# A change to a kernel

A Trainium2 kernel in Tile. Each change is traced through the code before it is run; then its result is given, and at the end why.

## The inputs

From the reference program:

~~~python
D_MODEL = 1024
BATCH = 1
SEQ = 256
DEPTH = 2
CTX_LEN = 256
GRID_W = 64
HEAD_DIM = 64
ROPE_BASE = 10000.0
N_MOD = 9
FFN_DIM = 2816
A_HEADS = 4
A_VDIM = 2 * HEAD_DIM
B_HEADS = 4
B_KDIM = 64
B_VDIM = 128
GATE_RANK = 16
GATE_TAU = 16.0
GLA_CHUNK = 64
C_HEADS = 8
C_KV_HEADS = 2
WINDOW = 128
Q_BLOCK = 128
KEY_SPAN = Q_BLOCK + 2 * WINDOW
NEG_INF = -1e30
MIX_SIZES = (A_HEADS * 2 * HEAD_DIM, A_HEADS * 2 * HEAD_DIM, A_HEADS * A_VDIM,
             B_HEADS * B_KDIM, B_HEADS * B_KDIM, B_HEADS * B_VDIM, 2 * GATE_RANK, B_HEADS * B_VDIM,
             C_HEADS * HEAD_DIM, C_KV_HEADS * HEAD_DIM, C_KV_HEADS * HEAD_DIM, 3 * D_MODEL)
IN_COLS = sum(MIX_SIZES)
SPLITS = tuple(int(s) for s in np.cumsum(MIX_SIZES)[:-1])
kernel_name = 'hybrid_prefix_dit_block'
_first_inputs = setup_inputs
_narrow_inputs = setup_inputs
~~~

The reference program's inputs, by name, type and shape:

~~~text
x: float32 [1, 256, 1024]
c: float32 [1, 1024]
ctx: float32 [1, 256, 1024]
c_ctx: float32 [1024]
w_ada: float32 [2, 1024, 9216]
b_ada: float32 [2, 9216]
norm_g: float32 [2, 3, 1024]
w_ffn1_in: float32 [2, 1024, 5632]
w_ffn1_out: float32 [2, 2816, 1024]
w_ffn2_in: float32 [2, 1024, 5632]
w_ffn2_out: float32 [2, 2816, 1024]
w_mix_in: float32 [2, 1024, 6944]
diff_lambda: float32 [2, 4, 64]
diff_subln: float32 [2, 128]
gla_gate_w: float32 [2, 2, 16, 256]
gla_gate_b: float32 [2, 2, 256]
gla_norm: float32 [2, 128]
swa_sink: float32 [2, 8]
w_br_a: float32 [2, 512, 1024]
w_br_b: float32 [2, 512, 1024]
w_br_c: float32 [2, 512, 1024]
w_mix_out: float32 [2, 1024, 1024]
final_g: float32 [1024]
~~~

## The kernel

This version passes the check below. Parts that the changes do not touch are left out, as marked.

~~~python
import math
from collections import deque
from contextlib import ExitStack
import concourse.bass as bass
import concourse.tile as tile
from concourse import mybir
from concourse._compat import with_exitstack
F32 = mybir.dt.float32
F32R = mybir.dt.float32r
U32 = mybir.dt.uint32
ACTF = mybir.ActivationFunctionType
ALU = mybir.AluOpType
AX = mybir.AxisListType
D = 1024
KD = 8
T = 256
FFN = 2816
KF = FFN // 128
DEPTH = 2
EPS = 1e-6
AQ, AK, AV = 0, 512, 1024
BQ, BK, BV, GLOW, RR = 1536, 1792, 2048, 2560, 2592
CQ, CK = 3104, 3616
GATES = 3872
C_COS, C_SIN, C_TRI, C_WIN, C_ID = 0, 256, 512, 1024, 1280
C_COLS = 1408
N_STAGE, N_SPLIT = 4, 3
N_SLOT = 77
LAGS = (0, 2, 4, 5)
LAGS_C = (0, 2, 3)
WEIGHTS = (1.0, 1.0, 0.8, 2.0)
class Ring:
    def __init__(self, pool, n, prefix):
        self.pool, self.prefix, self.count = pool, prefix, 0
        self.free = deque(f"{prefix}{i}" for i in range(n))
        self.n = n
        self.low = n
        self.held = {}
    def get(self, dtype=F32, shape=(128, 512)):
        assert self.free, f"{self.prefix}: none left"
        tag = self.free.popleft()
        self.low = min(self.low, len(self.free))
        self.count += 1
        t = self.pool.tile(list(shape), dtype, name=f"{self.prefix}_t{self.count}", tag=tag, bufs=1)
        self.held[id(t)] = (t, tag)
        return t
    def put(self, *tiles):
        for t in tiles:
            self.free.append(self.held.pop(id(t))[1])
class Unit:
    def __init__(self, src, shape, parts, split=True):
        self.src, self.shape, self.parts, self.split = src, shape, parts, split
        self.raw = self.hi = self.lo = None
        self.turned = 0
        self.far = False
class Halves:
    def __init__(self, views):
        self.views = views
    def __getitem__(self, at):
        p, k, c = at
        return self.views[k // 2][p, k % 2, c]
def f32(ap):
    return ap.bitcast(F32)
@with_exitstack
def trunk_kernel(ctx: ExitStack, tc: tile.TileContext, a: dict, out: bass.AP, dbg=None):
    nc = tc.nc
    const = ctx.enter_context(tc.tile_pool(name="const", bufs=1))
    wp = ctx.enter_context(tc.tile_pool(name="w", bufs=1))
    sp = ctx.enter_context(tc.tile_pool(name="s", bufs=1))
    small = ctx.enter_context(tc.tile_pool(name="small", bufs=4))
    pp = ctx.enter_context(tc.tile_pool(name="pp", bufs=1, space=bass.MemoryType.PSUM))
    ctx.enter_context(tc.manual_schedule())
    S = Ring(sp, N_SLOT, "s")
    P = Ring(pp, 8, "p")
    def mm(o, l, r, start=True, stop=True):
        nc.tensor.matmul(o, l, r, start=start, stop=stop)
    def mm3(o, lh, ll, rh, rl, start, stop):
        mm(o, lh, rh, start, False)
        mm(o, lh, rl, False, False)
        mm(o, ll, rh, False, stop)
    def act(o, i, f, **kw):
        nc.scalar.activation(out=o, in_=i, func=f, **kw)
    def tt(o, x, y, op):
        nc.vector.tensor_tensor(out=o, in0=x, in1=y, op=op)
    def stt(o, x, s, y, op0, op1):
        nc.vector.scalar_tensor_tensor(out=o, in0=x, scalar=s, in1=y, op0=op0, op1=op1)
    def split(src, hi, lo):
        act(hi, src, ACTF.Copy)
        tt(lo, src, f32(hi), ALU.subtract)
    def col(v, name):
        t = const.tile([128, 1], F32, name=name)
        nc.vector.memset(t, v)
        return t
    kf = const.tile([128, C_COLS], F32, name="kf")
# ... lines 95 to 101 left out
    ones_d = const.tile([128, 128], F32, name="ones_d")
    nc.vector.memset(ones_d, 1.0 / D)
    sc = const.tile([128, KD, 32], F32, name="sc")
    nc.vector.memset(sc, 0.0)
    cols = [const.tile([128, 108], F32, name=f"cols{l}") for l in range(DEPTH)]
    mods = [const.tile([128, 9, KD, 2], F32, name=f"mods{l}") for l in range(DEPTH)]
    sink = const.tile([128, DEPTH, 8], F32, name="sink")
    lamb = const.tile([128, DEPTH], F32, name="lamb")
    NG, BADA, SUB, GN, FG = 0, 24, 96, 97, 98
# ... lines 111 to 115 left out
    def first_loads():
        cr = raw["c"] = S.get()
        nc.sync.dma_start(out=cr[0:8, 0:128], in_=a["c"].rearrange("o (k p) -> (o k) p", p=128))
        nc.scalar.dma_start(out=cr[8:16, 0:128], in_=a["c_ctx"].rearrange("(k p) -> k p", p=128))
        nc.scalar.dma_start(out=kf[:, C_ID:C_ID + 128], in_=a["k_f"][:, C_ID:C_ID + 128])
        for l in range(DEPTH):
            r = raw["rows", l] = S.get()
            nc.gpsimd.dma_start(out=r[24:96, 0:128], in_=a["b_ada"][l].rearrange("(k p) -> k p", p=128))
            nc.gpsimd.dma_start(out=r[0:24, 0:128], in_=a["norm_g"][l].rearrange("n (k p) -> (n k) p", p=128))
            nc.gpsimd.dma_start(out=r[96:97, 0:128], in_=a["diff_subln"][l:l + 1, :])
            nc.gpsimd.dma_start(out=r[97:98, 0:128], in_=a["gla_norm"][l:l + 1, :])
            nc.gpsimd.dma_start(out=r[98:106, 0:128], in_=a["final_g"].rearrange("(k p) -> k p", p=128))
    def token_loads():
        for half in range(2):
            for t in range(4):
                r = raw["t", half, t] = S.get()
                src = a["x"] if t < 2 else a["ctx"]
                nc.sync.dma_start(out=r, in_=src[0, (t % 2) * 128:(t % 2 + 1) * 128, half * 512:(half + 1) * 512])
    def opening():
        cr = raw.pop("c")
        ps = P.get()
        nc.tensor.transpose(ps[:, 0:16], cr[0:16, 0:128], ident[0:16, 0:16])
        act(sc[:, :, 0:1], ps[:, 0:8].rearrange("p (k o) -> p k o", o=1), ACTF.Silu)
        act(sc[:, :, 1:2], ps[:, 8:16].rearrange("p (k o) -> p k o", o=1), ACTF.Silu)
        P.put(ps)
        S.put(cr)
        exp_ln_tables()
    def params(l):
        r = raw.pop(("rows", l))
        ps = P.get()
        nc.tensor.transpose(ps[:, 0:106], r[0:106, 0:128], ident[0:106, 0:106])
        nc.vector.tensor_copy(out=cols[l][:, 0:106], in_=ps[:, 0:106])
        P.put(ps)
        S.put(r)
    def tokens(k):
        half, j = divmod(k, 4)
        ps = P.get()
        for t in range(4):
            nc.tensor.transpose(ps[:, t * 128:(t + 1) * 128], raw["t", half, t][:, j * 128:(j + 1) * 128], ident)
        xt[k] = S.get()
        if k % 2:
            nc.vector.tensor_copy(out=xt[k], in_=ps)
        else:
            act(xt[k], ps, ACTF.Copy)
        square(k, slice(0, 2 * T), ps)
        P.put(ps)
        if j == 3:
            S.put(*[raw.pop(("t", half, t)) for t in range(4)])
    def side_loads():
        nc.sync.dma_start(out=kf[:, 0:C_ID], in_=a["k_f"][:, 0:C_ID])
        for l in range(DEPTH):
            nc.sync.dma_start(out=sink[:, l, :], in_=a["swa_sink"][l:l + 1, :].to_broadcast([128, 8]))
            lp = S.get()
            nc.sync.dma_start(
                out=lp[:, 0:256],
                in_=a["diff_lambda"][l].rearrange("(o i) d -> o (i d)", o=1).to_broadcast([128, 256]),
            )
            v = lp[:, 0:256].rearrange("p (i m d) -> p i m d", i=2, m=2)
            pr = lp[:, 256:384].rearrange("p (i d) -> p i d", i=2)
            tt(pr, v[:, :, 0, :], v[:, :, 1, :], ALU.mult)
            s = small.tile([128, 2], F32, name="lam_s")
            nc.vector.tensor_reduce(out=s, in_=pr, axis=AX.X, op=ALU.add)
            e = small.tile([128, 2], F32, name="lam_e")
            act(e, s, ACTF.Exp)
            lam_init = 0.8 - 0.6 * math.exp(-0.3 * l)
            stt(lamb[:, l:l + 1], e[:, 1:2], lam_init, e[:, 0:1], ALU.subtract, ALU.subtract)
            S.put(lp)
    ada_ps = {}
    def ada_product(l, i, k, w, b0=0, nb=KD):
        if k == 0:
            ada_ps[l, i] = P.get()
        ps = ada_ps[l, i]
        for g in range(4):
            mm(
                ps[32 * g:32 * g + 32, 0:32 * nb].rearrange("p (b c) -> p b c", c=32),
                sc[:, k, :],
                w.rearrange("p (b g c) -> p b g c", g=4, c=32)[:, :, g, :],
                k == 0, k == KD - 1,
            )
        if k < KD - 1:
            return
        tr = S.get()
        nc.vector.transpose(out=tr[:, 0:32 * nb], in_=ps[:, 0:32 * nb])
        P.put(ps)
        m = mods[l][:, i, b0:b0 + nb]
        def wide(c0):
            c = cols[l][:, c0 + b0:c0 + b0 + nb]
            return c.rearrange("p (b o) -> p b o", o=1).to_broadcast([128, nb, 2])
        tt(m, tr[:, 0:32 * nb].rearrange("p (b r) -> p b r", r=32)[:, :, 0:2], wide(BADA + 8 * i), ALU.add)
        S.put(tr)
        if i % 3 == 1:
            stt(m, m, 1.0, wide(NG + 8 * (i // 3)), ALU.add, ALU.mult)
        elif i in (2, 8):
            nc.vector.tensor_scalar_mul(out=m, in0=m, scalar1=0.5)
    def ada_units(l, i):
        def part(k):
            return lambda u: ada_product(l, i, k, u.raw)
        return [
            Unit(a["w_ada"][l, 128 * k:128 * k + 128, D * i:D * i + D], (1, D), [part(k)], split=False)
            for k in range(KD)
        ]
    def first_ada(b0):
        w = {}
        def load_(i, k):
            w[i, k] = S.get()
            c0 = D * i + 128 * b0
            nc.sync.dma_start(out=w[i, k], in_=a["w_ada"][0, 128 * k:128 * k + 128, c0:c0 + 512])
        def product(i, k):
            ada_product(0, i, k, w[i, k], b0, 4)
            S.put(w.pop((i, k)))
        ik = [(i, k) for i in (1, 0) for k in range(KD)]
        return [lambda x=x: load_(*x) for x in ik], [lambda x=x: product(*x) for x in ik]
    def exp_ln_tables():
        nc.scalar.preload_act_table_set("natural_log_exp_and_others")
    def streams(n):
        return [(s, slice(T * s, T * s + T)) for s in range(n // T)]
    st = {}
    put_off = deque()
    def later(f, parts=1):
        put_off.append((n_part + parts, f))
    def square(m, c, x=None):
        x = x or xt[m]
        if m == 0:
            if c.start == 0:
                st["sq"] = S.get()
            act(st["sq"][:, c], x[:, c], ACTF.Square)
        else:
            sq = S.get()
            act(sq[:, c], x[:, c], ACTF.Square)
            tt(st["sq"][:, c], st["sq"][:, c], sq[:, c], ALU.add)
            S.put(sq)
    def rstd_of(ps, c, o, scale=1.0):
        act(o[:, c], ps[:, c], ACTF.Ln, bias=eps, scale=scale)
        act(o[:, c], o[:, c], ACTF.Exp, scale=-0.5)
    def scale_of(c):
        if c.start == 0:
            st["r"] = S.get()
        ps = P.get()
        mm(ps[:, c], ones_d, st["sq"][:, c])
        rstd_of(ps, c, st["r"])
        P.put(ps)
    def modulate(l, ni, ss, ks):
        todo = deque()
        def low():
            k, s, c, t = todo.popleft()
            stt(hl[k][:, c], t[:, c], mods[l][:, 3 * ni, k, s:s + 1], f32(hh[k][:, c]), ALU.add, ALU.subtract)
            S.put(t)
        for k, s in ((k, s) for k in ks for s in ss):
            c = slice(T * s, T * s + T)
            if s == 0:
                hh[k], hl[k] = S.get(F32R), S.get(F32R)
            t = S.get()
            stt(t[:, c], xt[k][:, c], mods[l][:, 3 * ni + 1, k, s:s + 1], st["r"][:, c], ALU.mult, ALU.mult)
            act(hh[k][:, c], t[:, c], ACTF.Identity, bias=mods[l][:, 3 * ni, k, s:s + 1])
            if todo:
                low()
            todo.append((k, s, c, t))
        low()
    def norm_over():
        S.put(st["r"], st["sq"])
    def norm(l, ni, s, n):
        scale_of(slice(T * s, T * s + T))
        modulate(l, ni, (s,), range(KD))
        if T * s + T == n:
            norm_over()
    def drop_h():
        for k in range(KD):
            S.put(hh[k], hl[k])
    def wblock(w, r0, nk, c0, nc_):
        return w[r0:r0 + 128 * nk, c0:c0 + nc_].rearrange("(k p) c -> p k c", p=128)
    def residual(l, i, m, c, ps):
        for s in range(c.start // T, c.stop // T):
            cs = slice(T * s, T * s + T)
            stt(xt[m][:, cs], ps[:, cs], mods[l][:, i, m, s:s + 1], xt[m][:, cs], ALU.mult, ALU.add)
    def fm_units(w, c0, width, n, done, rh=None, kd=KD, r0=0, by_stream=False, turned=0):
        rh = rh or (lambda k: (hh[k], hl[k]))
        box = {}
        units = []
        nm = (width + 127) // 128
        cols_ = [slice(0, T), slice(T, n)] if by_stream and n > T else [slice(0, n)]
        for k0 in range(0, kd, 4):
            nk = min(4, kd - k0)
            def part(m, c, k0=k0, nk=nk):
                def go(u):
                    if k0 == 0 and c.start == 0:
                        box[m] = P.get()
                    ps = box[m]
                    cs = slice(128 * m, min(128 * m + 128, width))
                    for k in range(nk):
                        h, lo = rh(k0 + k)
                        mm3(
                            ps[0:cs.stop - cs.start, c], u.hi[:, k, cs], u.lo[:, k, cs], h[:, c], lo[:, c],
                            k0 + k == 0, k0 + k == kd - 1,
                        )
                    def out_():
                        if by_stream == "twice":
                            done(m, ps, c)
                        elif c.stop == n:
                            done(m, ps, slice(0, n))
                        if c.stop == n:
                            P.put(ps)
                    return k0 + nk == kd and out_
                return go
            u = Unit(wblock(w, r0 + 128 * k0, nk, c0, width), (nk, width), [part(m, c) for c in cols_ for m in range(nm)])
            u.cost = nk * nm * n
            u.turned = turned
            units.append(u)
        return units
    def across(before, between, norm_of, after, n):
        seq = []
        if n == T:
            for u in after:
                u.far = True
            seq += before + between + [("split", after[0]), lambda: norm_of(0), ("split", after[1])]
            return seq + after
        def parts(us, s, then=None, at=1):
            for i, u in enumerate(us):
                if s == 0:
                    seq.append(("prep", u))
                h = len(u.parts) // 2
                seq.extend(("part", u, p) for p in u.parts[h * s:h * s + h])
                if then and i + 1 == at:
                    seq.append(then)
            return not us and then and seq.append(then)
        for u in after:
            u.far = True
        seq.extend(("split", u) for u in after[:2])
        parts(before, 0)
        parts(before, 1, lambda: norm_of(0), 1)
        seq.extend(("split", u) for u in after[2:])
        seq.extend(between)
        parts(after, 0, lambda: norm_of(1), 2)
        parts(after, 1)
        return seq
    def ffn(l, w_in, w_out, n, gi, after, by_stream=True):
        first, units, last = [], [], []
        bounds = [0, 12, KF]
        for p0, p1 in zip(bounds, bounds[1:]):
            gs = {}
            for b in range(p0, p1, 2):
                sil = {}
                def up(m, ps, c, sil=sil):
                    sil[m] = S.get()
                    act(sil[m][:, c], ps[:, c], ACTF.Silu)
                def gate(m, ps, c, b=b, sil=sil, gs=gs):
                    s = sil.pop(m)
                    tt(s[:, c], s[:, c], ps[:, c], ALU.mult)
                    gs[b + m] = (S.get(F32R), S.get(F32R))
                    split(s[:, c], gs[b + m][0][:, c], gs[b + m][1][:, c])
                    S.put(s)
                us = fm_units(w_in[l], 128 * b, 256, n, up, by_stream=by_stream and b == 0)
                us += fm_units(w_in[l], FFN + 128 * b, 256, n, gate, by_stream=by_stream and b == 0)
                if b == 0:
                    first = us
                else:
                    units += us
            if p1 == KF:
                units += [drop_h, exp_ln_tables]
            for cb in range(0, KD, 2):
                end = p1 == KF and cb == KD - 2
                def down(m, ps, c, cb=cb, done=p1 == KF):
                    residual(l, gi, cb + m, c, ps)
                    if done:
                        after(cb + m, c)
                us = fm_units(
                    w_out[l], 128 * cb, 256, n, down, rh=lambda k, gs=gs, p0=p0: gs[p0 + k], kd=p1 - p0, r0=128 * p0,
                    by_stream=end and "twice",
                )
                if end:
                    last = us
                else:
                    units += us
            def free(gs=gs):
                for t in gs.values():
                    S.put(*t)
            if p1 < KF:
                units.append(free)
        return first, units, last, free
    def mixer(l, n):
        w = a["w_mix_in"][l]
        lam_init = 0.8 - 0.6 * math.exp(-0.3 * l)
        subg = small.tile([128, 1], F32, name="subg")
        aq, ak, av = {}, {}, {}
        bq, bk, bv, bkt = {}, {}, {}, {}
        cq, ck, cv, rr = {}, {}, {}, {}
        glow = {}
        la, kd = {}, {}
        oh = {}
        def rope(ps, nq):
            q, r = S.get(), S.get()
            act(q[:, 0:nq], ps[:, 0:nq], ACTF.Copy)
            for g in range(0, 128, 64):
                act(r[g:g + 32, 0:T], ps[g + 32:g + 64, 0:T], ACTF.Copy)
            for g in range(0, 128, 64):
                nc.vector.tensor_copy(out=r[g + 32:g + 64, 0:T], in_=ps[g:g + 32, 0:T])
            nc.gpsimd.tensor_tensor(out=r[:, 0:T], in0=r[:, 0:T], in1=sin, op=ALU.mult)
            nc.gpsimd.tensor_tensor(out=q[:, 0:T], in0=q[:, 0:T], in1=cos, op=ALU.mult)
            nc.gpsimd.tensor_tensor(out=q[:, 0:T], in0=q[:, 0:T], in1=r[:, 0:T], op=ALU.add)
            S.put(r)
            return q
        def keep(dst, b, nq, made):
            def done(m, ps, c):
                q = rope(ps, nq)
                later(lambda: dst.update({b + m: made(q)}))
            return done
        def tm_units(c0, dst):
            box = {}
            units = []
            for k0 in range(0, KD, 2):
                def part(t, k0=k0):
                    def go(u):
                        if k0 == 0:
                            box[t] = P.get()
                        ps = box[t]
                        ts = slice(128 * t, 128 * t + 128)
                        for k in range(2):
                            mm3(ps, hh[k0 + k][:, ts], hl[k0 + k][:, ts], u.hi[:, k, :], u.lo[:, k, :],
                                k0 + k == 0, k0 + k == KD - 1)
                        def out_():
                            dst[t] = S.get()
                            act(dst[t], ps, ACTF.Copy)
                            P.put(ps)
                        return k0 + 2 == KD and out_
                    return go
                units.append(Unit(wblock(w, 128 * k0, 2, c0, 512), (2, 512), [part(t) for t in range(4)]))
                units[-1].cost = 8 * 512
            return units
        def twice(dst, b, nq):
            def done(m, ps, c):
                for i in range(2):
                    h = 2 * (b + m) + i
                    dst[h] = S.get()
                    act(dst[h][0:64, 0:nq], ps[64 * i:64 * i + 64, 0:nq], ACTF.Copy)
                    nc.vector.tensor_copy(out=dst[h][64:128, 0:nq], in_=ps[64 * i:64 * i + 64, 0:nq])
            return done
        def bk_done(m, ps, c):
            twice(bk, 0, 2 * T)(m, ps, c)
        def bk_tokens():
            for i in range(2):
                pt = P.get()
                for j in range(2):
                    for h in range(4):
                        nc.tensor.transpose(
                            pt[:, 256 * j + 64 * h:256 * j + 64 * h + 64],
                            bk[h][0:64, 128 * (2 * i + j):128 * (2 * i + j) + 128], ident[0:64, 0:64],
                        )
                bkt[i] = S.get()
                act(bkt[i], pt, ACTF.Copy)
                P.put(pt)
        def ckv_done(m, ps, c):
            if m == 0:
                q = rope(ps, 2 * T)
                def keys():
                    for kv in range(2):
                        home = slice(64 * kv, 64 * kv + 64)
                        kh, kl = ck[kv] = S.get(F32R), S.get(F32R)
                        for i in range(2):
                            act(kh[64 * i:64 * i + 64, :], q[home, :], ACTF.Copy)
                        for i in range(2):
                            tt(kl[64 * i:64 * i + 64, :], q[home, :], f32(kh[home, :]), ALU.subtract)
                    S.put(q)
                later(keys)
            else:
                v = S.get()
                act(v, ps, ACTF.Copy)
                def values():
                    pt = P.get()
                    for t in range(4):
                        nc.tensor.transpose(pt[:, 128 * t:128 * t + 128], v[:, 128 * t:128 * t + 128], ident)
                    S.put(v)
                    cv[0] = S.get()
                    act(cv[0], pt, ACTF.Copy)
                    P.put(pt)
                later(values)
        def gate_weights():
            g = glow["w"] = S.get()
            nc.gpsimd.memset(g[0:33, :], 0.0)
            v = g.rearrange("p (h d e) -> p h d e", h=4, d=2)
            for d in range(2):
                nc.gpsimd.dma_start(
                    out=v[16 * d:16 * d + 16, :, d, :], in_=a["gla_gate_w"][l, d].rearrange("r (h e) -> r h e", e=64))
                nc.gpsimd.dma_start(
                    out=v[32:33, :, d, :], in_=a["gla_gate_b"][l, d:d + 1].rearrange("o (h e) -> o h e", e=64))
        def glow_done(m, ps, c):
            glow[0] = S.get()
            act(glow[0][0:32, :], ps[0:32, :], ACTF.Copy)
            nc.vector.memset(glow[0][32:33, :], 1.0)
        def r_done(b):
            def done(m, ps, c):
                t = S.get()
                sigmoid(t, ps, n)
                rr[b + m] = S.get()
                tt(rr[b + m][:, 0:n], t[:, 0:n], ps[:, 0:n], ALU.mult)
                S.put(t)
            return done
        def sigmoid(o, ps, n):
            act(o[:, 0:n], ps[:, 0:n], ACTF.Exp, scale=-1.0)
            act(o[:, 0:n], o[:, 0:n], ACTF.Ln, bias=one)
            act(o[:, 0:n], o[:, 0:n], ACTF.Exp, scale=-1.0)
        def keys_of(s):
            return (0, 512) if s == 0 else (T, T)
        def transposed(p, nk):
            pt = P.get()
            for t in range(nk // 128):
                nc.tensor.transpose(pt[:, 128 * t:128 * t + 128], p[:, 128 * t:128 * t + 128], ident)
            S.put(p)
            o = S.get()
            act(o[:, 0:nk], pt[:, 0:nk], ACTF.Copy)
            P.put(pt)
            return o
        def head_norm(po, n, gcol, o, mul=None):
            sq = S.get()
            act(sq[:, 0:n], po[:, 0:n], ACTF.Square)
            return sq
        def halves(q):
            qs = [S.get(F32R) for _ in range(2)]
            for m in range(2):
                r, o = slice(64 * m, 64 * m + 64), slice(64 - 64 * m, 128 - 64 * m)
                act(qs[m][r, 0:n], q[r, 0:n], ACTF.Copy)
                tt(qs[m][o, 0:n], q[r, 0:n], f32(qs[m][r, 0:n]), ALU.subtract)
            S.put(q)
            return qs
        def doubled(k):
            kh, kl = [S.get(F32R) for _ in range(2)], S.get(F32R)
            for m in range(2):
                r = slice(64 * m, 64 * m + 64)
                act(kh[m][r, :], k[r, :], ACTF.Copy)
                nc.vector.tensor_copy(out=kh[m][64 - 64 * m:128 - 64 * m, :], in_=k[r, :])
                tt(kl[r, :], k[r, :], f32(kh[m][r, :]), ALU.subtract)
            S.put(k)
            return kh, kl
        def score(o, q, m, c, kh, kl):
            r = slice(64 * m, 64 * m + 64)
            mm(o, q[:, c], kh, True, False)
            mm(o, q[r, c], kl[r], False, True)
        def a_items():
            o_ps = {}
            def item(h, s, qb, first, last):
# ... lines 554 to 556 left out
                def s0():
# ... lines 558 to 563 left out
                    v = small.tile([128, 8], F32, name="av_s")
# ... lines 565 to 579 left out
                def s1():
                    box["t"] = transposed(box["p"], nk)
                def s2():
                    if first:
                        o_ps[h] = P.get()
                    for t in range(nk // 128):
                        mm(o_ps[h][:, c], av[k0 // 128 + t][:, 128 * h:128 * h + 128],
                           box["t"][:, 128 * t:128 * t + 128], t == 0, t == nk // 128 - 1)
                    S.put(box["t"])
                    if last:
                        box["sq"] = head_norm(o_ps[h], n, None, None)
                def s3():
                    if last:
                        finish_head(o_ps[h], box["sq"], subg, None, "a", h)
# ... lines 594 to 600 left out
        def finish_head(po, sq, gcol, mul, br, h):
# ... lines 602 to 612 left out
            oh[br, h] = (S.get(F32R), S.get(F32R))
            split(o[:, 0:n], oh[br, h][0][:, 0:n], oh[br, h][1][:, 0:n])
            if dbg:
                dbg(f"o{br}{l}{h}", o)
            S.put(o)
        def c_items():
            o_ps = {}
            def item(hp, s, qb, first, last):
# ... lines 621 to 624 left out
                def s0():
# ... lines 626 to 631 left out
                    v = small.tile([128, 12], F32, name="cv_s")
# ... lines 633 to 652 left out
                def s1():
                    box["t"] = [transposed(p, nk) for p in box["p"]]
                def s2():
# ... lines 656 to 664 left out
                    if last:
                        oh["c", hp] = (S.get(F32R), S.get(F32R))
                        split(o_ps[hp][:, 0:n], oh["c", hp][0][:, 0:n], oh["c", hp][1][:, 0:n])
                        P.put(o_ps[hp])
                return [s0, s1, s2]
# ... lines 670 to 680 left out
                def s0():
                    ps = P.get()
                    mm(ps, glow[0][0:33, ts], glow["w"][0:33, :])
                    e = S.get()
                    act(e, ps, ACTF.Abs)
                    act(e, e, ACTF.Exp, scale=-1.0)
                    act(e, e, ACTF.Ln, bias=one)
                    la[t] = S.get()
                    stt(la[t], ps, 0.0, e, ALU.min, ALU.subtract)
                    P.put(ps)
                    S.put(e)
# ... lines 692 to 751 left out
                    def state(d, ch):
                        return sts[ch // 4][64 * d:64 * d + 64, 128 * (ch % 4):128 * (ch % 4) + 128]
# ... lines 754 to 783 left out
                def s3():
                    finish_head(box["po"], box["sq"], cols[l][:, GN:GN + 1], rr.pop(h), "b", h)
                return [s0, s1, s2, s3]
            return items, [head(h) for h in range(4)]
        def turns(items, lags=(0, 1, 2, 3)):
            out_ = []
            for t in range(len(items) + max(lags[len(i) - 1] for i in items)):
                fs = []
                for s in range(max(len(i) for i in items) - 1, -1, -1):
                    i = t - lags[s]
                    if 0 <= i < len(items) and s < len(items[i]):
                        fs.append(items[i][s])
                out_.append(lambda fs=fs: [f() for f in fs])
            return out_
        def and_then(ts, *more):
            return ts[:-1] + [lambda: [f() for f in (ts[-1], *more)]]
        ys = {}
        def merge_units(br, bi, w_br):
            units = []
            for mb in range(0, KD, 2):
                sg = {}
                def gate(m, ps, c, sg=sg):
                    sg[m] = S.get()
                    sigmoid(sg[m], ps, n)
                def branch(m, ps, c, mb=mb, sg=sg):
                    g = sg.pop(m)
                    y = mb + m
                    if bi == 0:
                        tt(g[:, 0:n], g[:, 0:n], ps[:, 0:n], ALU.mult)
                        ys[y] = g
                    elif bi == 1:
                        tt(g[:, 0:n], g[:, 0:n], ps[:, 0:n], ALU.mult)
                        nc.gpsimd.tensor_tensor(out=ys[y][:, 0:n], in0=ys[y][:, 0:n], in1=g[:, 0:n], op=ALU.add)
                        S.put(g)
                    else:
                        tt(g[:, 0:n], g[:, 0:n], ps[:, 0:n], ALU.mult)
                        tt(g[:, 0:n], g[:, 0:n], ys[y][:, 0:n], ALU.add)
                        if dbg:
                            dbg(f"y{l}{y}", g)
                        S.put(ys[y])
                        ys[y] = (S.get(F32R), S.get(F32R))
                        split(g[:, 0:n], ys[y][0][:, 0:n], ys[y][1][:, 0:n])
                        S.put(g)
                gcol = {"a": 0, "b": 1, "c": 2}[br]
                units += fm_units(w, GATES + D * gcol + 128 * mb, 256, n, gate)
                if mb == 0:
                    units.append("need " + br)
                units += fm_units(w_br, 128 * mb, 256, n, branch, rh=lambda k: oh[br, k], kd=4)
            def free():
                for h in range(4):
                    S.put(*oh[br, h])
            return units + [free]
        def spread(units, groups):
            todo = deque((g, t, wt) for g, (ts, wt) in groups.items() for t in ts)
            whole = sum(wt for _, _, wt in todo)
            ends = max(i for i, u in enumerate(units) if isinstance(u, str) and u.startswith("need"))
            cost = sum(u.cost for u in units[:ends] if isinstance(u, Unit))
            may, out_, gone, put = set(), [], 0.0, 0.0
            def pop():
                nonlocal put
                _, t, wt = todo.popleft()
                put += wt
                out_.append(t)
            for u in units:
                if isinstance(u, str):
                    what, g = u.split()
                    if what == "may":
                        may.add(g)
                    else:
                        while any(x[0] == g for x in todo):
                            pop()
                elif not isinstance(u, Unit):
                    out_.append(u)
                else:
                    out_.append(("prep", u))
                    for f in u.parts:
                        out_.append(("part", u, f))
                        gone += u.cost / len(u.parts)
                        while todo and todo[0][0] in may and put / whole < gone / cost:
                            pop()
            return out_ + [t for _, t, _ in todo]
        def scaled_subln():
            nc.vector.tensor_scalar_mul(out=subg, in0=cols[l][:, SUB:SUB + 1], scalar1=1.0 - lam_init)
        def free_a():
            for t in range(4):
                S.put(av.pop(t))
        def free_c():
            S.put(*ck.pop(0), *ck.pop(1), cv.pop(0))
        def free_b():
            S.put(bkt.pop(0), bkt.pop(1))
            for t in range(4):
                S.put(bv.pop(t))
        def free_la():
            for t in range(4):
                S.put(la.pop(t), kd.pop(t))
        prog = [scaled_subln]
        first = fm_units(w, AK, 256, 2 * T, keep(ak, 0, 2 * T, doubled), by_stream=True, turned=256)
        first += fm_units(w, AK + 256, 256, 2 * T, keep(ak, 2, 2 * T, doubled), by_stream=True, turned=256)
        p1 = []
        for b in range(0, 4, 2):
            p1 += fm_units(w, AQ + 128 * b, 256, n, keep(aq, b, n, halves), turned=256)
        p1 += tm_units(AV, av)
        prog += p1
        p2 = fm_units(w, CK, 256, 2 * T, ckv_done, turned=128)
        for b in range(0, 4, 2):
            p2 += fm_units(w, CQ + 128 * b, 256, n, keep(cq, b, n, halves), turned=256)
        p2 += glow_units(w, glow_done) + ["may c"]
        p2 += fm_units(w, BK, 256, 2 * T, bk_done)
        p2 += [lambda: later(bk_tokens)]
        p2 += fm_units(w, BQ, 256, n, twice(bq, 0, n))
        p2 += tm_units(BV, bv)
        p2 += [gate_weights, "may B", "may b"]
        dec, heads = gla_items()
        p2 += merge_units("a", 0, a["w_br_a"][l])
        for b in range(0, 4, 2):
            p2 += fm_units(w, RR + 128 * b, 256, n, r_done(b))
        p2 += merge_units("c", 1, a["w_br_c"][l])
        p2 += merge_units("b", 2, a["w_br_b"][l])
        prog += spread(["may a"] + p2, {
            "a": (and_then(turns(a_items(), LAGS), free_a), WEIGHTS[0]),
            "c": (and_then(turns(c_items(), LAGS_C), free_c), WEIGHTS[1]),
            "B": (and_then(turns(dec), lambda: S.put(glow.pop(0), glow.pop("w"))), WEIGHTS[2]),
            "b": (and_then(turns(heads), free_b, free_la), WEIGHTS[3]),
        })
        prog.append(drop_h)
        last = []
        for cb in range(0, KD, 2):
            end = cb == KD - 2
            def fin(m, ps, c, cb=cb):
                residual(l, 5, cb + m, c, ps)
                square(cb + m, c)
            us = fm_units(
                a["w_mix_out"][l], 128 * cb, 256, n, fin, rh=lambda k: ys[k], by_stream=end and "twice")
            if end:
                last = us
            elif cb == 2:
                prog[-1:] = [us[0], prog[-1], us[1]]
            else:
                prog += us
        def free_y():
            for k in range(KD):
                S.put(*ys[k])
        return first, prog, last, free_y
    def glow_units(w, done):
        box = {}
        def go(u):
            ps = P.get()
            for k in range(KD):
                mm3(ps[0:32, :], u.hi[:, k, :], u.lo[:, k, :], hh[k], hl[k], k == 0, k == KD - 1)
            done(0, ps, None)
            P.put(ps)
        u = Unit(wblock(w, 0, KD, GLOW, 32), (KD, 32), [go])
        u.cost = KD * 2 * T
        return [u]
    fin = {"t": [], "xg": {}}
    def to_out(m, c):
        square(m, c)
        xg = fin["xg"][m] = S.get()
        nc.vector.tensor_scalar_mul(out=xg[:, c], in0=xt[m][:, c], scalar1=cols[0][:, FG + m:FG + m + 1])
        if m >= 2:
            turned(m - 2)
    def turned(m):
        if m % 4 == 0:
            fin["t"].append([P.get(), P.get()])
        xg = fin["xg"].pop(m)
        for t in range(2):
            nc.tensor.transpose(
                fin["t"][m // 4][t][:, 128 * (m % 4):128 * (m % 4) + 128], xg[:, 128 * t:128 * t + 128], ident)
        S.put(xg)
    def final():
        turned(6)
        turned(7)
        r = small.tile([128, 2], F32, name="final_r")
        ps = P.get()
        for t in range(2):
            mm(ps[:, 2 * t:2 * t + 2], st["sq"][:, 128 * t:128 * t + 128], ones_d[:, 0:2])
        act(r, ps[:, 0:4].rearrange("p (t o) -> p t o", o=2)[:, :, 0], ACTF.Ln, bias=eps)
        act(r, r, ACTF.Exp, scale=-0.5)
        for hf in range(2):
            for t in range(2):
                o = S.get()
                if t:
                    nc.vector.tensor_scalar_mul(out=o, in0=fin["t"][hf][t], scalar1=r[:, t:t + 1])
                    nc.sync.dma_start(out=out[128 * t:128 * t + 128, 512 * hf:512 * hf + 512], in_=o)
                else:
                    act(o, fin["t"][hf][t], ACTF.Copy, scale=r[:, t:t + 1])
                    nc.scalar.dma_start(out=out[128 * t:128 * t + 128, 512 * hf:512 * hf + 512], in_=o)
    def mixed(units, fill, every=1):
        fill = list(fill)
        out_, seen = [], 0
        for u in units:
            out_.append(u)
            if isinstance(u, Unit):
                seen += 1
                if seen % every == 0 and fill:
                    out_.append(fill.pop(0))
        return out_ + fill
    N2 = 2 * T
    def ada_of(l, which):
        return [u for i in which for u in ada_units(l, i)]
    f1 = [ffn(l, a["w_ffn1_in"], a["w_ffn1_out"], N2, 2, square, l > 0) for l in range(DEPTH)]
    f2 = [ffn(0, a["w_ffn2_in"], a["w_ffn2_out"], N2, 8, square), ffn(1, a["w_ffn2_in"], a["w_ffn2_out"], T, 8, to_out)]
    mx = [mixer(0, N2), mixer(1, T)]
    (early_loads, early), (late_loads, late) = (first_ada(b) for b in (0, 4))
    up, gate, up2 = f1[0][0][0:2], f1[0][0][2:4], f1[0][1][0:2]
    firsts = [up[0], gate[0], up2[0]]
    for u in firsts:
        u.far = True
    prog = [opening] + [lambda k=k: tokens(k) for k in range(KD)] + late_loads[0:8] + [lambda: ahead(3)] + late_loads[8:]
    prog += early[0:7] + [lambda: [params(l) for l in range(DEPTH)]]
    prog += early[7:13] + [("split", up[0]), lambda: scale_of(slice(0, 2 * T))] + early[13:]
    prog += [
        lambda: modulate(0, 0, (0, 1), range(4)), ("split", gate[0]), ("split", up2[0]),
        up[0], *late[0:8], gate[0], *late[8:],
        lambda: modulate(0, 0, (0, 1), range(4, 8)), norm_over, up2[0], up[1], gate[1], up2[1],
    ]
    prog += mixed(f1[0][1][2:], [side_loads] + ada_of(0, (2, 4, 3, 5, 7, 6, 8)))
    prog += across(f1[0][2], [f1[0][3]], lambda s: norm(0, 1, s, N2), mx[0][0], N2)
    prog += mx[0][1]
    prog += across(mx[0][2], [mx[0][3]], lambda s: norm(0, 2, s, N2), f2[0][0], N2)
    prog += mixed(f2[0][1], ada_of(1, (1, 0, 2, 4, 3, 5, 7)))
    prog += across(f2[0][2], [f2[0][3]], lambda s: norm(1, 0, s, N2), f1[1][0], N2)
    prog += mixed(f1[1][1], ada_of(1, (6,)))
    prog += across(f1[1][2], [f1[1][3]], lambda s: norm(1, 1, s, N2), mx[1][0], N2)
    prog += mx[1][1]
    rest = ada_of(1, (8,))
    prog += across(mx[1][2], [mx[1][3]] + rest[:3], lambda s: norm(1, 2, s, T), f2[1][0], T)
    prog += mixed(f2[1][1], rest[3:], 2) + f2[1][2] + [f2[1][3], final]
    flat = []
    for p in prog:
        if isinstance(p, Unit):
            flat.append(("prep", p))
            flat += [("part", p, g) for g in p.parts]
        else:
            flat.append(p)
    todo = [p[1] for p in flat if isinstance(p, tuple) and p[0] == "prep"]
    left = {id(u): len(u.parts) for u in todo}
    ring = [u for u in todo if u.split and not u.far]
    def split_unit(u, src, hi, lo):
        t = u.turned
        if t:
            v = src[:, :, 0:t].rearrange("p k (h a s f) -> p k h s a f", a=2, s=2, f=16)
            vh = hi[:, :, 0:t].rearrange("p k (h s a f) -> p k h s a f", a=2, s=2, f=16)
            vl = lo[:, :, 0:t].rearrange("p k (h s a f) -> p k h s a f", a=2, s=2, f=16)
            for s in range(2):
                split(v[:, :, :, s], vh[:, :, :, s], vl[:, :, :, s])
        if t < u.shape[1]:
            split(src[:, :, t:], hi[:, :, t:], lo[:, :, t:])
    def load(u):
        nk, ncol = u.shape
        t = wp.tile([128, 1024], F32, name=f"wr{n_load}", tag="wr", bufs=N_STAGE)
        if u.split:
            u.raw = t[:, 0:nk * ncol].rearrange("p (k c) -> p k c", k=nk)
        else:
            u.raw = t
        nc.sync.dma_start(out=u.raw, in_=u.src)
    def part(u):
        nk, ncol = u.shape
        if u.far:
            u.bufs = [[S.get(F32R) for _ in range(2)] for _ in range(2)]
            views = [[b.rearrange("p (k c) -> p k c", k=2) for b in pair] for pair in u.bufs]
            u.hi, u.lo = (Halves(v) for v in views)
            for i in range(2):
                split_unit(u, u.raw[:, 2 * i:2 * i + 2], views[0][i], views[1][i])
        else:
            th = wp.tile([128, 1024], F32R, name=f"wh{n_ring}", tag="wh", bufs=N_SPLIT)
            tl = wp.tile([128, 1024], F32R, name=f"wl{n_ring}", tag="wl", bufs=N_SPLIT)
            u.hi = th[:, 0:nk * ncol].rearrange("p (k c) -> p k c", k=nk)
            u.lo = tl[:, 0:nk * ncol].rearrange("p (k c) -> p k c", k=nk)
            split_unit(u, u.raw, u.hi, u.lo)
    def raw_is_over(u):
        return u.hi is not None if u.split else not left[id(u)]
    parted = [u for u in todo if u.split]
    for i, u in enumerate(parted):
        u.at = i
    n_ring = n_load = over = n_part = 0
    def ahead(upto=len(todo)):
        nonlocal n_load, n_ring, over
        while True:
            if n_load < upto and (n_load < N_STAGE or raw_is_over(todo[n_load - N_STAGE])):
                load(todo[n_load])
                n_load += 1
            elif over < len(parted) and not left[id(parted[over])]:
                over += 1
            elif (
                n_ring < len(ring) and ring[n_ring].raw is not None and ring[n_ring].at < over + N_SPLIT
                and (n_ring < N_SPLIT or not left[id(ring[n_ring - N_SPLIT])])
            ):
                part(ring[n_ring])
                n_ring += 1
            else:
                break
    first_loads()
    token_loads()
    for i, f in enumerate(early_loads):
        f()
        if i == 12:
            ahead(1)
    ahead(2)
    for p in flat:
        if callable(p):
            p()
        elif p[0] == "split":
            if p[1].raw is not None:
                part(p[1])
        elif p[0] == "part":
            n_part += 1
            while put_off and put_off[0][0] < n_part:
                put_off.popleft()[1]()
            u = p[1]
            if u.far and u.hi is None:
                part(u)
            end = p[2](u)
            left[id(u)] -= 1
            if u.far and not left[id(u)]:
                S.put(*u.bufs[0], *u.bufs[1])
            ahead()
            if end:
                end()
_INS = ['x', 'c', 'ctx', 'c_ctx', 'w_ada', 'b_ada', 'norm_g', 'w_ffn1_in', 'w_ffn1_out', 'w_ffn2_in', 'w_ffn2_out',
        'w_mix_in', 'diff_lambda', 'diff_subln', 'gla_gate_w', 'gla_gate_b', 'gla_norm', 'swa_sink',
        'w_br_a', 'w_br_b', 'w_br_c', 'w_mix_out', 'final_g']
def constants():
    import numpy as np
    f = np.zeros((128, C_COLS), np.float32)
    row = np.repeat(np.arange(T // 64, dtype=np.float32), 64)
    colm = np.tile(np.arange(64, dtype=np.float32), T // 64)
    fr = np.power(np.float32(10000.0), -np.arange(16, dtype=np.float32) / np.float32(16)).astype(np.float32)
    ar, ac = row[:, None] * fr, colm[:, None] * fr
    ang = np.concatenate([ar, ac, ar, ac], axis=-1).T
    sign = np.where(np.arange(64)[:, None] < 32, np.float32(-1), np.float32(1))
    f[:, C_COS:C_COS + T] = np.tile(np.cos(ang), (2, 1))
    f[:, C_SIN:C_SIN + T] = np.tile(sign * np.sin(ang), (2, 1))
    i = np.arange(128)
    same = (i[:, None] // 64) == (i[None, :] // 64)
    s, t = i[:, None], i[None, :]
    for n, m in enumerate((s <= t, s >= t, s > t, s < t)):
        f[:, C_TRI + 128 * n:C_TRI + 128 * (n + 1)] = (same & m) / 16.0
    f[:, C_WIN:C_WIN + 128] = np.where(t <= s, 0.0, -8e30)
    f[:, C_WIN + 128:C_WIN + 256] = np.where(t >= s, 0.0, -8e30)
    f[:, C_ID:C_ID + 128] = np.eye(128)
    return {"k_f": f}
def kernel(**inputs):
    import numpy as _np
    import concourse.bacc as _bacc
    import concourse.tile as _tile
    from concourse import mybir as _mybir
    from concourse.bass_utils import run_bass_kernel_spmd as _run
    nc = _bacc.Bacc("TRN2", target_bir_lowering=False, num_devices=1)
    arrays, aps = {}, {}
    given = {n: _np.ascontiguousarray(inputs[n]) for n in _INS}
    given.update(constants())
    for name, v in given.items():
        arrays[f"in_{name}_dram"] = v
        aps[name] = nc.dram_tensor(f"in_{name}_dram", v.shape, _mybir.dt.from_np(v.dtype), kind="ExternalInput").ap()
    out = nc.dram_tensor("out_0_dram", (T, D), F32, kind="ExternalOutput").ap()
    with _tile.TileContext(nc) as tc:
        trunk_kernel(tc, aps, out)
    r = _run(nc, [arrays], core_ids=[0])
    return r.results[0]["out_0_dram"].reshape(1, T, D)
~~~

## The check

Each version is built for the chip and then run in the instruction-level simulator with its race detector on. The run must end, and the outputs must be finite and agree with the reference within bounds. A version can fail by a data race, a semaphore race, a deadlock, NaN or inf, wrong values, a read of memory that it has not written, or a refusal by the build. The simulator fills memory that was never written with NaN and refuses most reads of bytes that still belong to an earlier tile. Tile gives a tile its slot at its first write; tiles of one tag take their slots in the order in which the code first writes them, while other ready work may be reordered; a deadlock over slots is found when the kernel is built.

## Change 1, to the kernel above

~~~diff
--- before.py
+++ after.py
@@ -1008,7 +1008,7 @@
     prog += mx[1][1]
     rest = ada_of(1, (8,))
     prog += across(mx[1][2], [mx[1][3]] + rest[:3], lambda s: norm(1, 2, s, T), f2[1][0], T)
-    prog += mixed(f2[1][1], rest[3:], 2) + f2[1][2] + [f2[1][3], final]
+    prog += mixed(f2[1][1], rest[3:], 6) + f2[1][2] + [f2[1][3], final]
     flat = []
     for p in prog:
         if isinstance(p, Unit):
~~~

### Trace

1. The diff has one hunk. The third argument of `mixed(f2[1][1], rest[3:], 2)` becomes 6. It moves five `w_ada` units of layer 1, index 8, later in the program. Touched are the `wr` stage order, the PSUM bank held in `ada_ps[1, 8]`, one `S` tile `tr`, and the time at which `mods[1][:, 8]` is written. No shape or operand changes.

2. What is in `rest`? `ada_of(1, (8,))` gives `KD` = 8 units, k = 0..7. `rest[:3]` (k = 0, 1, 2) goes into the `between` list of `across`, as before. `rest[3:]` holds k = 3, 4, 5, 6, 7.

3. Are all five placed inside the host list? `f2[1][1]` is the `units` list of `ffn(1, ..., T, 8, to_out)`. With `bounds = [0, 12, 22]`, the first pass has b = 0..10. Each b gives 2 up units and 2 gate units; b = 0 goes to `first`, so 5 * 4 = 20 remain. Down has kd = 12, hence 3 units for each of cb = 0, 2, 4, 6: 12 units, numbers 21 to 32. The second pass adds 20, then 9 more down units (cb = 6 is `last`). The total is 61. With every = 6 the fills land after units 6, 12, 18, 24 and 30, so none falls to the tail.

4. Who writes `mods[1][:, 8]`? In `ada_product`, `if k < KD - 1: return` leaves the write to k = 7 alone: `tt(m, tr[...], wide(BADA + 8 * i), ALU.add)`, then `tensor_scalar_mul` by 0.5 for i in (2, 8). No other printed line writes index 8 of `mods[1]`; the declaration `mods = [const.tile(...)]` is not followed by a memset, unlike `sc`. Lines 95 to 101 precede the declaration. Lines 111 to 115 are left out and are not guessed at; the printed `raw` and `xt` uses suggest nothing about `mods`.

5. Who reads it first? `down` calls `residual(l, gi, cb + m, c, ps)` with gi = 8, and it does so in both passes: only `after` is gated by `done`. `residual` reads `mods[l][:, i, m, s:s + 1]` as the pointer scalar of a vector `stt` that writes `xt[m][:, cs]`.

6. Run the positions by hand. Before the change k = 7 came after unit 10, ahead of unit 21, so the first down residual found it written. Now: after 6, k = 3; after 12, k = 4; after 18, k = 5; units 21, 22, 23 are cb = 0, and the third has `k0 + nk == kd` (8 + 4 == 12), so `end()` runs `done(m, ps, slice(0, n))` for m = 0 and 1. At that point k = 6 has not even been issued (after 24). Units 26 and 29 do the same for cb = 2 and 4. Only after unit 30 does k = 7 write index 8.

7. Could `ahead()` or `later` move the product earlier? `ahead` only loads and splits weights; products run from the `("part", u, g)` entries in `flat` order. The vector reads in `residual` are traced before the write, so dependency tracking sees a write after a read and keeps that order; it cannot supply the value. The early reads therefore stand before the only write.

8. What do those bytes hold? `mods[1]` is in the `const` pool with its own name, and other indices were written earlier, so the tile has its slot, but the part at index 8 is unwritten. The simulator's fill there is NaN.

9. Remaining places: slots and banks. `ada_ps[1, 8]` keeps one of 8 banks up to unit 30. Up and gate of one b need at most 4 and down needs 2, so 5 at most. `S` holds 16 for h, 8 for xt, 24 for `gs` and a few temporaries: one more `tr` is well under 77. The `wr` stage is still taken in `todo` order, and each ada unit reaches `left` = 0 at its part, so loads go on.

10. Forecast: the certain fault is the read of `mods[1][:, 8, m, 0]` by the residuals after units 23, 26 and 29, ahead of the write after unit 30. It is a read of memory never written. No slot deadlock or race is expected before it.

Verdict before the run: it reads memory that it has not written, or goes out of bounds (chance of passing: 3 in 100).

### Result

The version read memory that it had not written, or went out of bounds.

~~~text
RuntimeError: Attempt to read data for sbuf tensor mods1_84 (id: 14) accessed memory that's uninitialized
~~~

## Trying a fix

Steps 6 and 8 found it: the message's tensor `mods1_84` is `mods[1]`, its uninitialized part index 8, read at unit 23 and written after unit 30. Five fills must end by unit 22, so `every` can be at most 4; `_84` and id 14 are only labels.

~~~diff
--- before.py
+++ after.py
@@ -1009,5 +1009,5 @@
     rest = ada_of(1, (8,))
     prog += across(mx[1][2], [mx[1][3]] + rest[:3], lambda s: norm(1, 2, s, T), f2[1][0], T)
-    prog += mixed(f2[1][1], rest[3:], 6) + f2[1][2] + [f2[1][3], final]
+    prog += mixed(f2[1][1], rest[3:], 4) + f2[1][2] + [f2[1][3], final]
     flat = []
     for p in prog:
~~~

With 4, the fills follow units 4, 8, 12, 16 and 20, so k = 7 writes index 8 before unit 23 runs its residuals. The fills stay later than with the original 2. The ada bank joins at most 4 gate banks out of 8, `tr` fits beside about 50 of 77 slots, and stages keep `todo` order. The remaining risk is a fault that the first one hid, which looks small. Chance of passing: 96 in 100.

The patched version passed the check.

The run confirms that 4 puts the k = 7 product, after unit 20, ahead of every read of index 8; nothing was run on a chip. The patch cures the fault, since the value is now written before the residual reads it. It gives up the spacing of 6 yet keeps the last fill later than the original's unit 10. Another place to mend, not run, is the split of `rest`: with `rest[:5]` in the `across` call and `rest[5:]` here, three fills at a spacing of 6 would end after unit 18, also ahead of unit 23.

## Why change 1 failed

Program order fixes which value is read, and tracking dependencies keeps a read that stands before the write. The rule comes from the code: `mixed` orders the fills by count alone and knows nothing of their consumers. Before the change, the short spacing protected these lines, with k = 7 placed after unit 10.

On a chip (not run) the code has the residual multiply by whatever those SBUF bytes hold, so `xt[0]` to `xt[5]` would be wrong.

The trace in hindsight. Step 6 decided it: the fill positions, set against the first down residual. A recount agrees: 20 + 12 + 20 + 9 = 61 units, with all five fills inside the list. Step 9's bounds on banks and `S` tiles hold, though loose. Step 4 left open the omitted lines near the `mods` declaration; the message settles that none of them fills the bytes that were read. No slot fault was reported before the read, and the patched version showed none that it had hidden.

To carry over. When a change spaces out filler work, count the position of the last filler, the one that writes the result, against the first consumer in the host list, including consumers that run in an earlier pass than the final one.
